# A change to a kernel

A Trainium2 kernel in Tile. Each change is traced through the code before it is run; then its result is given, and at the end why.

## The inputs

From the reference program:

~~~python
D_MODEL = 1024
BATCH = 1
SEQ = 256
DEPTH = 2
N_NSA_HEADS = 8
N_NSA_KV = 2
NSA_GROUP = N_NSA_HEADS // N_NSA_KV
N_SB_HEADS = 4
N_FOX_HEADS = 4
HEAD_DIM = D_MODEL // (N_NSA_HEADS + N_SB_HEADS + N_FOX_HEADS)
MIX_WIDTH = (N_NSA_HEADS + N_SB_HEADS + N_FOX_HEADS) * HEAD_DIM
ROPE_DIM = HEAD_DIM // 4
ROPE_THETA = 500000.0
CMP_BLOCK = 32
CMP_STRIDE = 16
CMP_HIDDEN = HEAD_DIM
SEL_BLOCK = 64
SEL_TOPK = 16
WINDOW = 512
Q_BLOCK = 128
SEL_Q_BLOCK = 32
MEM_LEN = 256
N_MEM_HEADS = 4
MEM_HEAD_DIM = 64
D_FF = 2816
CONV_WIDTH = 3
EPS = 1e-6
NSA_Q = N_NSA_HEADS * HEAD_DIM
NSA_KV = N_NSA_KV * HEAD_DIM
NSA_GATES = 3 * N_NSA_HEADS
SB_W = N_SB_HEADS * HEAD_DIM
FOX_W = N_FOX_HEADS * HEAD_DIM
IN_COLS = NSA_Q + 6 * NSA_KV + NSA_GATES + 3 * SB_W + 3 * FOX_W + N_FOX_HEADS
GRID_W = 64
CTX_LEN = 256
N_MOD = 6
DN_QK_HEADS = 8
DN_V_HEADS = 16
DN_HEAD_DIM = 128
DN_REP = DN_V_HEADS // DN_QK_HEADS
DN_KEY_W = DN_QK_HEADS * DN_HEAD_DIM
DN_CONV = 5
DN_CHUNK = 64
def setup_inputs(seed=0):
    out = dict(first_inputs(seed))
    for name, value in second_inputs(seed + 1).items():
        if name != "x":
            out[name + "_2"] = value
    return out
def setup_inputs(seed=0):
    import zlib
    import numpy as np
    out = dict(_drawn_inputs(seed))
    spreads = {}
    factors = {'norm_mix': 2.997,
     'b_forget': 3.286,
     'cmp_pe_k': 8.0,
     'norm_cross': 8.0,
     'norm_mem': 7.036,
     'conv_b': 4.113,
     'norm1_g_2': 6.154,
     'norm2_g_2': 35.747,
     'final_g_2': 7.392,
     'dn_norm_g_2': 8.0,
     'att_qn_g_2': 8.0,
     'att_kn_g_2': 8.0}
    for name, (base, spread) in spreads.items():
        noise = np.random.default_rng([zlib.crc32(name.encode()), seed]).standard_normal(out[name].shape)
        drawn = base * np.exp(spread * noise) if base else spread * noise
        out[name] = jnp.asarray(drawn.astype(out[name].dtype))
    for name, factor in factors.items():
        out[name] = (out[name] * factor).astype(out[name].dtype)
    return out
~~~

## The kernel

This version passes the check below. Parts that the changes do not touch are left out, as marked.

~~~python
import copy
import numpy as np
import concourse.bass as bass
import concourse.bacc as _bacc
import concourse.tile as tile
from concourse import mybir
from concourse._compat import with_exitstack
from concourse.bass_utils import run_bass_kernel_spmd
F32 = mybir.dt.float32
F32R = mybir.dt.float32r
I32 = mybir.dt.int32
U32 = mybir.dt.uint32
# ... lines 13 to 15 left out
PSUM = bass.MemoryType.PSUM
DRAM = bass.MemoryType.DRAM
D = 1024
S = 256
# ... lines 20 to 44 left out
def make_consts():
# ... lines 46 to 60 left out
    half = 8
# ... lines 62 to 64 left out
    for tt in range(2):
        sl = slice(tt * 128, tt * 128 + 128)
# ... lines 67 to 85 left out
    row, col = (t // 64).astype(f), (t % 64).astype(f)
# ... lines 87 to 89 left out
    for tt in range(2):
        sl = slice(tt * 128, tt * 128 + 128)
# ... lines 92 to 95 left out
    for nm, c in (("cst0", base), ("cst1", c1), ("cst2", c2), ("cst3", c3), ("cst4", c4)):
        o, parts = 0, []
# ... lines 98 to 106 left out
        self.parts, self.offs, self.n = [], {}, 0
# ... lines 108 to 114 left out
def first_layout(a):
# ... lines 116 to 148 left out
    for i in range(2):
        w2.append(np.concatenate([a["cmp_wk2"][i], a["cmp_wk2"][i], a["cmp_wv2"][i]], 1))
# ... lines 151 to 196 left out
    E.beside, E.due, E.rate, E.paced = steps, 0, rate, paced
# ... lines 198 to 207 left out
def weave(main, fill, a, b, E=None):
    t = 0
    for _ in main:
        t += a
        while t >= b:
            t -= b
            if E is None or E.last is None:
                next(fill, None)
            else:
                with E.tc.issue_after(E.last):
                    next(fill, None)
def drain(*gens):
    for g in gens:
        for _ in g:
# ... lines 222 to 225 left out
def setup(ctx, tc, aps, voffs):
    E = Env()
    E.nc, E.tc, E.a, E.voffs = tc.nc, tc, aps, voffs
    E.ctx = ctx
    nc = tc.nc
    E.cp = ctx.enter_context(tc.tile_pool(name="const", bufs=1))
    E.wp = E.ps = E.nb = E.wu = None
    E.sp = SPL
    E.cst, E.xps = {}, {}
    E.beside, E.due, E.rate, E.last, E.paced, E.first = None, 0, 0, None, 0, None
    load_const(E, E.cp, "cst0")
    E.ones = E.cp.tile([128, 128], F32, name="ones")
    nc.vector.memset(E.ones, 1.0)
    E.mhalf = E.cp.tile([128, 16], F32, name="mhalf")
    nc.gpsimd.memset(E.mhalf, -0.5)
    E.ident = C(E, "ident")
    E.vec = {}
    E.evn = 0
# ... lines 244 to 247 left out
    E.cst[name] = t
# ... lines 249 to 257 left out
    E.vec[pk] = t
def wtile(E, ap, off, kt, width):
    out = []
    per = max(1, E.wu // width)
# ... lines 262 to 272 left out
class psum:
    def __init__(self, E, name, **tags):
        self.E, self.tags, self.c = E, tags, E.tc.tile_pool(name=name + "ps", bufs=1, space=PSUM)
    def __enter__(self):
        self.old = self.E.ps, self.E.nb
        self.E.ps, self.E.nb = self.c.__enter__(), self.tags
    def __exit__(self, *e):
        self.c.__exit__(*e)
        self.E.ps, self.E.nb = self.old
class phase:
    def __init__(self, E, name, wb, side=None, wu=1024, **tags):
        self.wu = wu
        self.E, self.tags, self.name, self.wb, self.side = E, tags, name, wb, side
    def __enter__(self):
        E = self.E
        self.old = (E.ps, E.wp, E.nb, E.wu)
        self.c1 = E.tc.tile_pool(name=self.name + "ps", bufs=1, space=PSUM, side=self.side)
        self.c2 = E.tc.tile_pool(name=self.name + "wt", bufs=self.wb, side=self.side)
        E.wp, E.wu = self.c2.__enter__(), self.wu
        if self.tags:
            E.ps, E.nb = self.c1.__enter__(), self.tags
    def __exit__(self, *e):
        E = self.E
# ... lines 296 to 298 left out
        E.ps, E.wp, E.nb, E.wu = self.old
def bank(E, tag, name):
    ps, n = E.xps.get(tag) or (E.ps, E.nb[tag])
    return ps.tile([128, 512], F32, name=name, tag=tag, bufs=n)
def acc(E, name="acc"):
    return bank(E, "acc" if "acc" in E.nb else "ps", name)
def pst(E, name="ps"):
    return bank(E, "ps" if "ps" in E.nb else "S", name)
def acc2(E):
    return [acc(E), bank(E, "o" if "o" in E.nb else "acc", "acc")]
def mm(E, out, lhsT, rhs, start, stop):
    return E.nc.tensor.matmul(out, lhsT=lhsT, rhs=rhs, start=start, stop=stop)
def evac(E, out, in_):
    E.evn += 1
    if E.evn % 2:
        E.nc.scalar.copy(out, in_)
    else:
        E.nc.vector.tensor_copy(out, in_)
# ... lines 317 to 324 left out
def rstd(E, pool, x, n, w, name):
    nc = E.nc
    ss = pool.tile([128, n], F32, name=name + "ss", tag="ss")
    for t in range(n):
        dve = t % 2 and w == D
        sq = pool.tile([128, w], F32, name=name + "sq", **(dict(tag="xn", bufs=2) if dve else dict(tag="sq")))
# ... lines 331 to 336 left out
def norm_T(E, pool, x, gain, name, shift=None, tag=None, side=None):
    hT = pool.tile([128, 8, 256], F32, name=name, tag=tag or "hT")
    with E.tc.tile_pool(name=name + "n", bufs=1, side=side) as tmp:
        norm_T_(E, tmp, x, gain, name, shift, hT)
    return hT
def norm_T_(E, pool, x, gain, name, shift, hT):
# ... lines 343 to 345 left out
    for t in range(2):
# ... lines 347 to 351 left out
        xn.append(y)
    for c in range(8):
        if c % 2 == 0:
            p = pst(E)
# ... lines 356 to 382 left out
def lin_cols_(E, hT, ap, off, nt, fn):
    for t in range(nt):
        w = wtile(E, ap, off + t * D * 128, 8, 128)
        o = acc(E)[:, 0:256]
# ... lines 387 to 393 left out
def split(E, P, src, i):
# ... lines 395 to 397 left out
    l = P.tile([128, 512], F32R, name="sl", tag="l")[:, :n]
# ... lines 399 to 401 left out
    else:
        nc.scalar.copy(h, src)
    eng = nc.vector if lo else nc.gpsimd
    E.pin = eng.tensor_tensor(out=l, in0=src, in1=h.bitcast(F32), op=ALU.subtract).ins
    return h, l
def split_x(E, P, hT, name, xs=None, nb=0):
# ... lines 408 to 411 left out
    for k in range(n):
# ... lines 413 to 415 left out
        else:
            nc.scalar.copy(hi, hT[:, k])
# ... lines 418 to 423 left out
def lin_rows_split(E, P, xs, w, width, fn):
    p = [acc(E) for _ in range(2)]
# ... lines 426 to 437 left out
def lin_cols_split(E, P, xs, ap, off, nt, fn, tag="acc", nb=0, xf=None):
    nc = E.nc
    k0 = 4 if xf is not None else 0
    for t in range(nt):
        p = bank(E, tag, "acs")
# ... lines 443 to 457 left out
        if nb:
            s = P.tile([128, 256], F32, name="ssum", tag="s", bufs=2)
            nc.scalar.copy(s[:, nb:256], p[:, 256:512 - nb])
            nc.scalar.copy(s[:, 0:nb], p[:, 512 - nb:512])
# ... lines 462 to 465 left out
def softmax_pairs(E, pool, jobs, causal, scale):
# ... lines 467 to 470 left out
    def products(job):
        S_ = [bank(E, "S", "S"), bank(E, "S", "S")]
# ... lines 473 to 478 left out
    for ji, job in enumerate(jobs):
# ... lines 480 to 483 left out
        for g in range(2):
# ... lines 485 to 515 left out
            t = bank(E, "pt", "PTp")
# ... lines 517 to 519 left out
            nc.scalar.copy(pt[:, :n], t[:, :n])
# ... lines 521 to 535 left out
def cross_kv(E, PK, PM, i, memT_d):
# ... lines 537 to 543 left out
    lin_cols(E, mT, a["w_mk"], i * D * 256, 2, lambda t, p: evac(E, kmT[:, t], p))
    w = wtile(E, a["w_mv"], i * D * 256, 8, 256)
    lin_rows(E, mT, w, 256, lambda tt, p: evac(E, vm[:, tt], p))
    return kmT, vm
def first_layer(E, i, x, memT_d):
# ... lines 549 to 553 left out
    with tc.tile_pool(name=f"fl{i}", bufs=1) as P1:
# ... lines 555 to 570 left out
        def f1(tt, p):
            nc.vector.tensor_copy(qk[:, tt, 512:896], p[:, :384])
            for g in range(2):
                nc.scalar.copy(dup[:, tt, 2 + g],
                               p[:, 384 + g * 64:448 + g * 64][:, None, :].to_broadcast([128, 2, 64]))
        def f2(tt, p):
            evac(E, vr[:, tt, :512], p)
        def f3(tt, p):
            evac(E, vr[:, tt, 512:768], p[:, :256])
            nc.vector.tensor_copy(gl[:, tt], p[:, 256:284])
        w1, w2 = [], []
        for kv in range(2):
            t = E.wp.tile([128, 1024], F32, name=f"cw1{kv}", tag="w")
            nc.scalar.dma_start(t, a["cw1"][i * 2 + kv])
            w1.append(t)
# ... lines 586 to 604 left out
        for b in range(0, 6, 2):
            p = pst(E)
# ... lines 607 to 611 left out
            evac(E, qkT[:, b:b + 2].rearrange("p a b -> p (a b)"), p)
        kd = PQ.tile([128, 4, 256], F32, name="kd")
        for b in range(2):
            p = pst(E)
# ... lines 616 to 621 left out
            nc.scalar.copy(kd[64:128, 2 * b:2 * b + 2, 0:255], pv[64:128, :, 1:256])
        kb = PQ.tile([128, 2, 16, 30], F32, name="kb")
        hid_ps = acc(E, "hid")
# ... lines 625 to 639 left out
        p = pst(E)
# ... lines 641 to 652 left out
        pT = pst(E)
        for tt in range(2):
            p = pst(E)
# ... lines 656 to 672 left out
        evac(E, ptc, pT[:120, 0:256])
        class Nsa(Job):
# ... lines 675 to 677 left out
            def begin(self):
                j = self.j
                if self.br == 0:
                    Nsa.o[j] = o = bank(E, "o", "o")[:, :256]
# ... lines 682 to 692 left out
            def end(self):
                if self.br == 1:
                    evac(E, oT[:, self.j], Nsa.o[self.j])
        softmax_pairs(E, WK, [Nsa(j, br) for j in range(4) for br in range(2)], True, 1.0)
# ... lines 697 to 713 left out
        p = pst(E)
# ... lines 715 to 720 left out
        p2 = pst(E)
# ... lines 722 to 724 left out
        T, L, Z = [], [], []
        for hh in range(4):
            pr, g = hh // 2, hh % 2
            z = bank(E, "S", "Z")
# ... lines 729 to 736 left out
            nc.scalar.copy(at, z[:, :384])
            T.append(t1)
            Z.append(at)
# ... lines 740 to 743 left out
        for hh in range(4):
# ... lines 745 to 750 left out
            zi = bank(E, "S", "Zi")
# ... lines 752 to 754 left out
            zs.append(zi)
        for hh in range(4):
# ... lines 757 to 763 left out
            if g == 0:
                o = bank(E, "o", "o")[:, :256]
            pv_mm(E, o[g * 64:g * 64 + 64], lambda kb: vr[:, kb, 256 + hh * 64:320 + hh * 64], at, True, True, True)
            tick(E, 5)
            if g:
                evac(E, oT[:, 4 + pr], o)
        class Fox(Job):
            def __init__(self, pr):
                self.pr = pr
            def begin(self):
                self.o = bank(E, "o", "o")[:, :256]
# ... lines 775 to 785 left out
            def end(self):
                evac(E, oT[:, 6 + self.pr], self.o)
        softmax_pairs(E, WK, [Fox(pr) for pr in range(2)], True, 1.0)
# ... lines 789 to 797 left out
    with tc.tile_pool(name=f"fc{i}", bufs=1) as P1, tc.tile_pool(name=f"fcw{i}", bufs=2) as WK:
        hT = norm_T(E, P1, x, vec(f"norm_cross{i}"), "hcr")
        qT = P1.tile([128, 2, 256], F32, name="qT")
        lin_cols(E, hT, a["w_mq"], i * D * 256, 2, lambda t, p: evac(E, qT[:, t], p))
        oT = P1.tile([128, 2, 256], F32, name="oTc")
        class Cross(Job):
            def __init__(self, pr):
                self.pr = pr
            def begin(self):
                self.o = bank(E, "o", "o")[:, :256]
# ... lines 808 to 813 left out
            def end(self):
                evac(E, oT[:, self.pr], self.o)
        softmax_pairs(E, WK, [Cross(pr) for pr in range(2)], False, 0.125)
# ... lines 817 to 823 left out
    with tc.tile_pool(name=f"ff{i}", bufs=1) as P1, tc.tile_pool(name=f"ffw{i}", bufs=3) as WK, \
            tc.tile_pool(name=f"ffs{i}", bufs=FB) as PU:
        hT = norm_T(E, P1, x, vec(f"norm_ffn{i}"), "hff")
        xs = split_x(E, P1, hT, "xs")
        cw = [vec(f"conv_w{i}_{t}") for t in range(3)]
        cb = vec(f"conv_b{i}")
        aT = P1.tile([128, 2, 22, 256], F32R, name="aT")
        for t in range(22):
            cv = []
            def conv(half, o):
                ct = t + 22 * half
                u = WK.tile([128, 256], F32, name="cv", tag=f"cv{half}")
# ... lines 836 to 840 left out
                cv.append(u)
# ... lines 842 to 845 left out
            nc.scalar.copy(aT[:, 0, t], cv[0])
            nc.vector.tensor_tensor(out=aT[:, 1, t], in0=cv[0], in1=aT[:, 0, t].bitcast(F32), op=ALU.subtract)
        for n in range(2):
# ... lines 849 to 861 left out
            for tt in range(2):
                sl = x[tt][:, n * 512:n * 512 + 512]
                nc.vector.tensor_tensor(out=sl, in0=sl, in1=y[tt], op=ALU.add)
def bcast_row(E, pool, ap, n, name):
    t = pool.tile([128, n], F32, name=name)
    E.nc.scalar.dma_start(t, bass.AP(tensor=ap.tensor, offset=ap.offset, ap=[[0, 128], [1, n]]))
# ... lines 868 to 873 left out
def load_rows(E, pool, ap, name):
    x = []
    for t in range(2):
        xt = pool.tile([128, D], F32, name=f"{name}{t}")
        E.nc.scalar.dma_start(xt, ap[t * 128:t * 128 + 128])
        x.append(xt)
    return x
def first_block(E, pool, dram):
    nc, tc, a = E.nc, E.tc, E.a
    x = load_rows(E, pool, a["x"], "x")
    with tc.tile_pool(name="fb", bufs=1) as PB:
# ... lines 885 to 888 left out
        with tc.tile_pool(name="mem", bufs=1) as PM:
            memT = PM.tile([128, 8, 256], F32, name="memT")
            m = []
            for t in range(2):
                mt = PM.tile([128, D], F32, name=f"m{t}")
                nc.scalar.dma_start(mt, a["mem"][t * 128:t * 128 + 128])
                m.append(mt)
# ... lines 896 to 898 left out
            for c in range(0, 8, 2):
                p = pst(E)
# ... lines 901 to 904 left out
                evac(E, memT[:, c:c + 2].rearrange("p a b -> p (a b)"), p)
# ... lines 906 to 908 left out
        with tc.tile_pool(name="ffn", bufs=1) as PF:
# ... lines 910 to 912 left out
    return E.cp.tile([128, 48, 2], F32, name=f"ada{i}")
def ada(E, i, t, chunks, side=None):
    nc = E.nc
    b = V(E, "vec2", f"ab{i}")
    with E.tc.tile_pool(name=f"ada{i}{chunks[0]}", bufs=1, side=side) as P:
        for c in chunks:
            w = wtile(E, E.a["ada_w"], i * D * 6144 + c * D * 512, 8, 512)
            p = acc(E)
# ... lines 921 to 924 left out
            nc.scalar.copy(r, p[:, 0:128])
            q = pst(E)
# ... lines 927 to 931 left out
def ada_gain(E, t, par, st, g, name):
    nc = E.nc
    o = E.cp.tile([128, 8], F32, name=name)
    nc.vector.scalar_tensor_tensor(out=o, in0=t[:, (par + 1) * 8:(par + 2) * 8, st], scalar=1.0, in1=g,
                                   op0=ALU.add, op1=ALU.mult)
    sh = E.cp.tile([128, 8], F32, name=name + "s")
    nc.vector.tensor_copy(sh, t[:, par * 8:par * 8 + 8, st])
    return o, sh
def ada_row(E, pool, t, par, st, name):
    row = pool.tile([128, D], F32, name=name)
    for h in range(2):
        p = pst(E)
        for c in range(4):
            col = t[:, par * 8 + h * 4 + c, st:st + 1]
            mm(E, p[:, c * 128:c * 128 + 128], col.to_broadcast([128, 128]), E.ident, True, True)
        evac(E, row[:, h * 512:h * 512 + 512], p)
    return row
CH_TILE = (0, 1, 1, 0)
POS = (0, 2, 3, 1)
def dn_gates(E, P1, hT, side=None):
    nc, tc, a = E.nc, E.tc, E.a
    vec = lambda n: V(E, "vec2", n)
    G_ = Env()
    for n in ("beta", "nbeta", "bdec", "neG", "eGs", "g", "G"):
        setattr(G_, n, P1.tile([128, 4, 16], F32, name=n))
    G_.egl = P1.tile([128, 4, 2, 16], F32, name="egl")
    beta, g, G = G_.beta, G_.g, G_.G
    with tc.tile_pool(name="dng", bufs=1, side=side) as PA:
# ... lines 960 to 969 stand in the diff
            for half in range(2):
                dr = (half + s // 2) % 2
                sl = slice(half * 64, half * 64 + 64)
                o = CH_TILE[s] * 64 + dr * 32
                nc.vector.tensor_copy(beta[sl, s], p[sl, o:o + 16])
                nc.vector.tensor_copy(gr[sl, s], p[sl, o + 16:o + 32])
        nc.scalar.activation(beta, beta, AF.Sigmoid)
        nc.vector.tensor_scalar(G_.nbeta, beta, -1.0, None, op0=ALU.mult)
        dtb = vec("dtb").rearrange("p (s h) -> p s h", s=2)
        al = PA.tile([128, 2, 16], F32, name="al")
# ... lines 980 to 990 left out
        p = pst(E)
# ... lines 992 to 1004 left out
        for s in range(4):
            for half in range(2):
                dr = (half + s // 2) % 2
                o = 192 + half * 64 + s * 16
                nc.scalar.activation(G_.egl[:, s, dr], p[:, o:o + 16], AF.Exp)
# ... lines 1010 to 1013 left out
class banks:
    def __init__(self, E, name, side, **tags):
        self.E, self.name, self.side, self.tags = E, name, side, tags
    def __enter__(self):
        E = self.E
        self.c = E.tc.tile_pool(name=self.name, bufs=1, space=PSUM, side=self.side)
        ps = self.c.__enter__()
        E.xps = {t: (ps, n) for t, n in self.tags.items()}
    def __exit__(self, *e):
        self.c.__exit__(*e)
        self.E.xps = {}
def deltanet(E, x, A, B, gate, St_d, fresh, nm, side=None, late=None):
    nc, tc = E.nc, E.tc
    with tc.tile_pool(name=nm + "p", bufs=1, side=side) as P1:
        load_const(E, P1, "cst2")
        hT = norm_T(E, P1, x, A, "hdn", shift=B, side=side)
        with tc.tile_pool(name=nm + "s", bufs=1, side=side) as PS, tc.tile_pool(name=nm + "w", bufs=2, side=side) as WK, \
                tc.tile_pool(name=nm + "g", bufs=2, side=side) as PG, \
                tc.tile_pool(name=nm + "d", bufs=1, space=DRAM) as PD:
            dn_groups(E, P1, x, gate, St_d, fresh, hT, PG, PS, WK, PD, side, late)
def dn_groups(E, P1, x, gate, St_d, fresh, hT, PG, PS, WK, PD, side, late):
# ... lines 1035 to 1037 left out
    def proj(gi, res):
        kq = PG.tile([128, 4, 4, 2, 64], F32, name="kq")
        krow = PG.tile([128, 2, 4, 128], F32, name="krow")
        vrow = PG.tile([128, 2, 8, 128], F32, name="vrow")
        res.extend((kq, krow, vrow))
# ... lines 1043 to 1045 left out
    def proj_(parts, kq, krow, vrow):
        for kind, cidx in parts:
            st = {}
            def fconv(t, p):
                ct = cidx * 4 + t
# ... lines 1051 to 1055 left out
                                                   in1=u[:, os], op0=ALU.mult, op1=ALU.add)
                xs = WK.tile([128, 256], F32, name="cvs")
                uv = u.rearrange("p (c t) -> p c t", c=4)
                xv = xs.rearrange("p (c t) -> p c t", c=4)
                nc.scalar.activation(xv[:, 0:2], uv[:, 0::3], AF.Silu)
                nc.scalar.activation(xv[:, 2:4], uv[:, 1:3], AF.Silu)
                if kind >= 2:
                    pt = pst(E)
                    nc.tensor.transpose(pt[:, 0:128], xs[:, 0:128], E.ident)
                    nc.tensor.transpose(pt[:, 128:256], xs[:, 128:256], E.ident)
                    evac(E, vrow[:, :, (kind - 2) * 4 + t], pt[:, 0:256].rearrange("p (a d) -> p a d", a=2))
# ... lines 1067 to 1073 stand in the diff
                ss = WK.tile([128, 2, 4], F32, name="cvr")
                for ti in range(2):
                    for j in range(4):
                        sq = WK.tile([128, 128], F32, name="cvq")
                        nc.scalar.activation(sq, st[ti][:, j * 128:j * 128 + 128], AF.Square,
                                             accum_out=ss[:, ti, j:j + 1])
                ss = rsqrt(E, WK, ss, 1.0, "l2")
                if kind == 0:
                    nc.vector.tensor_scalar(ss, ss, 128.0 ** -0.5, None, op0=ALU.mult)
                s0 = 1 - kind
                for ti in range(2):
                    rows = krow[:, ti] if kind else WK.tile([128, 4, 128], F32, name="qrow", bufs=1)
                    nc.vector.tensor_tensor(out=rows, in0=st[ti].rearrange("p (j d) -> p j d", j=4),
                                            in1=ss[:, ti, :, None].to_broadcast([128, 4, 128]), op=ALU.mult)
                    pt = pst(E)
# ... lines 1089 to 1091 left out
                    nc.scalar.copy(kq[:, :, 2 * ti, s0], pv[:, :, 0])
                    nc.vector.tensor_copy(kq[:, :, 2 * ti + 1, 1 - s0], pv[:, :, 1])
            yield from lin_cols_(E, hT, a["dn_w_in"], cidx * D * 512, 4, fconv)
    def decay(gi, res):
# ... lines 1096 to 1098 left out
        for s in range(4):
            sg = s // 2
            U = C(E, f"U{sg}")
            p = pst(E)
            for hh in range(8):
                h = gi * 8 + hh
                for half in range(2):
                    sl = slice(half * 64, half * 64 + 64)
                    mm(E, p[sl, hh * 64:hh * 64 + 64], G_.g[sl, s, h:h + 1].to_broadcast([64, 64]),
                       U[sl, half * 64:half * 64 + 64], True, True)
# ... lines 1109 to 1113 left out
        for sg in range(2):
            sl = slice(2 * sg, 2 * sg + 2)
            nc.scalar.activation(N[:, sl], N[:, sl], AF.Exp)
# ... lines 1117 to 1120 left out
    def mats(gi, kq, res):
# ... lines 1122 to 1125 left out
        hs = slice(gi * 8, gi * 8 + 8)
        for ti, (cl, ch) in enumerate(((0, 1), (2, 3))):
            p = pst(E)
            for h in range(4):
                o = h * 128
                mm(E, p[0:64, o:o + 128], kq[:, h, cl, 0], kq[:, h, cl].rearrange("p a t -> p (a t)"), True, True)
                mm(E, p[64:128, o:o + 64], kq[:, h, ch, 1], kq[:, h, ch, 1], True, True)
                mm(E, p[64:128, o + 64:o + 128], kq[:, h, ch, 1], kq[:, h, ch, 0], True, True)
            evac(E, kk[:, ti].rearrange("p h n -> p (h n)"), p)
# ... lines 1135 to 1138 left out
        for s in range(4):
            ti, sg = CH_TILE[s], s // 2
            kv = kk[:, ti]
# ... lines 1142 to 1144 left out
            nc.vector.tensor_tensor(out=N[:, s], in0=N[:, s],
                                    in1=G_.nbeta[:, s, hs, None].to_broadcast([128, 8, 64]), op=ALU.mult)
# ... lines 1147 to 1172 left out
        T = Nm
# ... lines 1174 to 1177 left out
        nc.scalar.dma_start(mf(dT)[0:64], Tf[0:64])
        nc.scalar.dma_start(mf(dT)[64:128], Rf[64:128])
        Tc = PS.tile([128, 4, 8, 32], F32, name="Tc", bufs=1)
        for s in range(4):
            for half in range(2):
                dr = (half + s // 2) % 2
                for b in range(2):
                    r0 = half * 64 + b * 32
                    nc.sync.dma_start(Rc[r0:r0 + 32, s, :, b * 32:b * 32 + 32],
                                      dR[dr, s, :, b].rearrange("h j i -> j h i"))
                    if b == dr:
# ... lines 1189 to 1212 stand in the diff
        St = PS.tile([128, 2, 8, 128], F32, name="St")
        std = St_d.rearrange("p (d h e) -> p d h e", d=2, h=16)[:, :, gi * 8:gi * 8 + 8]
        if not fresh:
            nc.sync.dma_start(St, std)
        for s in range(4):
            ti, sg = CH_TILE[s], s // 2
            zero = fresh and s == 0
            last = s == 3 and not fresh
            for qh in range(4):
                tick(E, 4)
                yield
                hs = slice(2 * qh, 2 * qh + 2)
                gh = slice(gi * 8 + 2 * qh, gi * 8 + 2 * qh + 2)
                ov = ob[:, ti, hs]
                X = vrow[:, ti, hs]
                if not zero:
# ... lines 1229 to 1236 stand in the diff
                            mm(E, o[r:r + 64].rearrange("p h e -> p (h e)"), kq[:, qh, POS[c], sl],
                               St[:, dr, hs].rearrange("p h e -> p (h e)"), True, True)
                    for e in range(2):
                        h = gi * 8 + 2 * qh + e
                        nc.vector.scalar_tensor_tensor(out=X[:, e], in0=kx[:, e], scalar=G_.neG[:, s, h:h + 1],
                                                       in1=vrow[:, ti, 2 * qh + e], op0=ALU.mult, op1=ALU.add)
                    qs = ov if sg == 0 else WK.tile([128, 2, 128], F32, name="qs")
                    for e in range(2):
                        h = gi * 8 + 2 * qh + e
                        nc.scalar.mul(qs[:, e], qx[:, e], G_.eGs[:, s, h:h + 1])
                    if sg:
                        nc.gpsimd.tensor_tensor(out=ov, in0=ov, in1=qs, op=ALU.add)
                pb = bank(E, "tx", "tx")
                pv, po = (pb[:, j * 256:j * 256 + 256].rearrange("p (h e) -> p h e", h=2) for j in range(2))
                for e in range(2):
                    for half in range(2):
                        r = half * 64
                        mm(E, pv[r:r + 64, e], Rc[r:r + 64, s, 2 * qh + e], X[r:r + 64, e], True, True)
                vn = WK.tile([128, 2, 128], F32, name="vn")
                for e in range(2):
                    nc.scalar.mul(vn[:, e], pv[:, e], G_.beta[:, s, gi * 8 + 2 * qh + e:gi * 8 + 2 * qh + e + 1])
                if not last:
                    vd = WK.tile([128, 2, 128], F32, name="vd")
                    nc.vector.tensor_tensor(out=vd, in0=pv, in1=G_.bdec[:, s, gh, None].to_broadcast([128, 2, 128]),
                                            op=ALU.mult)
                for e in range(2):
                    for half in range(2):
                        r, ro = half * 64, (1 - half) * 64
                        mm(E, po[ro:ro + 64, e], qkT[r:r + 64, s, 2 * qh + e], vn[r:r + 64, e], True, True)
                if zero:
                    nc.scalar.copy(ov, po)
                else:
# ... lines 1269 to 1287 stand in the diff
        sz = PS.tile([128, 8, 256], F32, name="sz")
        res.append(sz)
        for hg in range(2):
            yield from lin_cols_(E, hT, a["dn_w_in"], (8 + gi * 2 + hg) * D * 512, 4,
                     lambda t, p: nc.scalar.activation(sz[:, hg * 4 + t], p, AF.Silu))
    def zproj2(res, xo, wo):
        sz = PS.tile([128, 8, 256], F32, name="sz")
        res.append(sz)
        for k in range(0, 8, 4):
            x2, src = xo[k // 4], hT[:, k:k + 4]
            nc.scalar.copy(x2[:, :, 0:256], src)
            nc.gpsimd.tensor_tensor(out=x2[:, :, 256:512], in0=src, in1=x2[:, :, 0:256].bitcast(F32), op=ALU.subtract)
        for t in range(8):
# ... lines 1301 to 1303 left out
            nc.scalar.copy(h, w)
            nc.gpsimd.tensor_tensor(out=l, in0=w, in1=h.bitcast(F32), op=ALU.subtract)
            p = acc(E)[:, 0:256]
# ... lines 1307 to 1313 left out
    def output(gi, ob, sz, xo, ws_):
        ob, sz = ob[0], sz[0]
        for hg in range(2):
            for tt in range(2):
                o = ob[:, tt, hg * 4:hg * 4 + 4]
                r = rstd(E, WK, [o[:, e] for e in range(4)], 4, 128, "on")
                pt = pst(E)
# ... lines 1321 to 1324 left out
                for j, c in enumerate(((3, 0), (2, 1))[tt]):
                    sl = (slice(None), slice(hg * 4, hg * 4 + 4), slice(c * 64, c * 64 + 64))
                    nc.vector.scalar_tensor_tensor(out=sz[sl], in0=pv[:, :, j * 64:j * 64 + 64], scalar=vec("dng"),
                                                   in1=sz[sl], op0=ALU.mult, op1=ALU.mult)
                if tt:
                    src = sz[:, hg * 4:hg * 4 + 4]
                    x2 = PG.tile([128, 4, 512], F32R, name="xo", tag=("vrow", "qkT")[hg])
                    xo.append(x2)
                    nc.scalar.copy(x2[:, :, 0:256], src)
# ... lines 1334 to 1336 left out
        for n in range(2):
            w = wtile(E, a["dn_w_out"], (n * 2 + gi) * D * 512, 8, 512)
            def fo(tt, p):
                y = WK.tile([128, 512], F32, name="yo", bufs=1)
                nc.vector.tensor_tensor(out=y, in0=p, in1=g1[:, n * 512:n * 512 + 512], op=ALU.mult)
                sl = x[tt][:, n * 512:n * 512 + 512]
                nc.vector.tensor_tensor(out=sl, in0=sl, in1=y, op=ALU.add)
            if n == 0:
                wo = [PG.tile([128, 2, 2, 512], F32R, name="wo", tag=t) for t in (("kq", "Rc", "kq", "Rc") if gi else ("kq", "Rc"))]
# ... lines 1346 to 1348 left out
            for k in range(8):
                if k % 2 == 0:
                    ws = wo[(n * 4 + k // 2) % len(wo)]
                    for j in range(2):
                        nc.scalar.copy(ws[:, 0, j], w[k + j])
# ... lines 1354 to 1367 left out
    da, db, pa, pb, za, zb, oa, ob, g1, xo, wo = ([] for _ in range(11))
# ... lines 1369 to 1372 left out
    E.first = None
# ... lines 1374 to 1391 left out
def peer_route(E, P, PI, WK, i, lin, done):
# ... lines 1393 to 1412 left out
    for cidx in range(4):
        q = PI.tile([128, 4, 256], F32, name="pq", bufs=2)
        lin(a["peer_wq"], i * D * 2048 + cidx * D * 512, 4, lambda t, p: evac(E, q[:, t], p))
        for tt in range(2):
            p = pst(E)
            for t in range(4):
                mm(E, p[:, t * 128:t * 128 + 128], q[:, t, tt * 128:tt * 128 + 128], skT[:, cidx * 4 + t], True, True)
            nc.scalar.copy(sc[tt][:, cidx * 4:cidx * 4 + 4].rearrange("p a b -> p (a b)"), p)
        drain(top(0, range(cidx * 4, cidx * 4 + 4)))
    yield
    for tt in range(2):
# ... lines 1424 to 1442 left out
        for c in range(2):
# ... lines 1444 to 1463 left out
            idf.append(r)
# ... lines 1465 to 1477 left out
def peer_prep(E, x, A, B, h_d, ix_d, gt_d, ixT):
    nc, tc = E.nc, E.tc
    def done(t, idx, gate, idf):
        nc.sync.dma_start(ix_d[t * 128:t * 128 + 128], idx)
        nc.sync.dma_start(gt_d[t * 128:t * 128 + 128], gate.rearrange("p h a -> p (h a)"))
        if t == 0:
            xf = WK.tile([128, 128], F32, name="xf")
            nc.vector.tensor_copy(xf, idx)
            p = pst(E)
            nc.tensor.transpose(p[:, 0:128], xf, E.ident)
            nc.vector.tensor_copy(ixT, p[:, 0:128])
    with phase(E, "pq", 1, side="right", acc=1, ps=1), tc.tile_pool(name="cp", bufs=1, side="right") as P, \
            tc.tile_pool(name="pcw", bufs=2, side="right") as WK:
        with phase(E, "pqw", 4, side="right"), tc.tile_pool(name="cpi", bufs=1, side="right") as PI:
            hT = norm_T(E, PI, x, A, "hp", shift=B, side="right")
            for t in range(2):
                for c in range(0, 8, 4):
                    p = pst(E)
# ... lines 1496 to 1498 left out
                    evac(E, h, p)
# ... lines 1500 to 1530 left out
def gather_sum_pe(E, P, R, s, ixT, co_d, y_d):
# ... lines 1532 to 1534 left out
    p = bank(E, "gy", "gy")
    nc.tensor.transpose(p[:, 0:16], cr, E.ident[0:16, 0:16])
    nc.scalar.copy(cT, p[:, 0:16])
    for t in range(0, 16, 4):
        gs = []
        for j in range(4):
# ... lines 1541 to 1544 left out
            gs.append(g)
            if j < 3:
                yield
        for n in range(2):
            p = bank(E, "gy", "gy")
# ... lines 1550 to 1552 left out
            nc.scalar.copy(gs[0][:, n * 512:n * 512 + 512], p)
        nc.sync.dma_start(y_d[s * 16 + t:s * 16 + t + 4], gs[0][0:128:32])
        yield
class Few:
    def __init__(self, E, P, R, nb, h_d, D_):
        self.E, self.P, self.R, self.n, self.nb, self.h_d = E, P, R, nb // 16, nb, h_d
# ... lines 1559 to 1571 left out
        self.E.nc.gpsimd.indirect_dma_start(out=g, out_offset=None, in_=self.E.a[tab],
                                            in_offset=bass.IndirectOffsetOnAxis(ap=self.ix[:, s, k:k + 1], axis=0))
        return g
    def steps(self, z):
# ... lines 1576 to 1588 left out
        for s in range(self.n):
            y = self.P.tile([128, D], F32, name=f"fy{s}")
            yield from gather_sum(self.E, self.R, self.ix[:, s], self.c[:, s], y)
            self.y.append(y)
    def finish(self, WK, x, g2):
        E, nc, nb = self.E, self.E.nc, self.nb
        p = bank(E, "gp", "yf")[:, 0:8 * nb].rearrange("p (c t) -> p c t", c=8)
# ... lines 1596 to 1600 left out
        for n in range(2):
            cs = slice(n * 512, n * 512 + 512)
            p = bank(E, "gp", "yT")[0:nb]
# ... lines 1604 to 1606 left out
class Dense:
    def __init__(self, E, P, i, x, few):
        self.E, self.i, self.few = E, i, few
# ... lines 1610 to 1612 left out
        self.left, self.at = 128, {}
        self.sl = P.tile([128, 4, 256], F32, name="sl")
        self.iota = P.tile([128, 128], F32, name="iota")
        E.nc.gpsimd.iota(self.iota, pattern=[[1, 128]], base=0, channel_multiplier=0,
                         allow_small_or_imprecise_dtypes=True)
    def prep(self, P, PU, nm):
        E, nc, tc = self.E, self.E.nc, self.E.tc
        with tc.tile_pool(name=nm + "w", bufs=2) as WK:
            fl = lambda t: t.rearrange("p h a -> p (h a)")
            lin = lambda *z: lin_cols_split(E, PU, self.xs, *z, tag="y", nb=self.nb, xf=self.xf)
            def done(t, idx, gate, idf):
                if t == 0 and self.few:
                    self.few.route(idx, gate)
                p = pst(E)
                for j, src in enumerate((idf[0], idf[1], gate)):
                    nc.tensor.transpose(p[:, j * 128:j * 128 + 128], fl(src), E.ident)
                nc.scalar.copy(self.sl[:, 0:3, t * 128:t * 128 + 128], p[:, 0:384].rearrange("p (j t) -> p j t", j=3))
                nc.scalar.mul(self.sl[:, 3, t * 128:t * 128 + 128], p[:, 256:384], -1.0)
# ... lines 1631 to 1633 left out
    def up(self, c, PU, n):
        E, nc, a = self.E, self.E.nc, self.E.a
        T, o1 = self.T, 2 * self.T
        p = bank(E, "y", "au")
        us = []
        for o in (4, 0):
            ut = E.wp.tile([128, 512], F32, name="ut", tag="w")
            nc.sync.dma_start(ut, a["peer_ut"][self.i, c, :, o:o + 4].rearrange("p k e -> p (k e)"))
            us.append(ut)
# ... lines 1643 to 1656 left out
        if self.nb:
            nc.scalar.copy(cf, p[:, T:o1])
# ... lines 1659 to 1668 left out
    def spread(self, WK, t, n):
        E, nc = self.E, self.E.nc
# ... lines 1671 to 1673 left out
        col = lambda j, k: self.sl[:, j, t + k:t + k + 1]
# ... lines 1675 to 1678 left out
        nc.vector.tensor_tensor(out=R, in0=self.iota[:, None, :].to_broadcast([128, 4, 128]),
                                in1=self.sl[:, 0, t:t + 4, None].to_broadcast([128, 4, 128]), op=ALU.is_equal)
        p = bank(E, "gp", "gp")
# ... lines 1682 to 1685 left out
        for h in range(2):
# ... lines 1687 to 1691 left out
            if m < 64:
                nc.scalar.copy(g[:, :, m:64], ph[:, :, m:64])
# ... lines 1694 to 1705 left out
    def down(self, PV, n, cs):
        E, nc, a = self.E, self.E.nc, self.E.a
        T = self.T
        first, last = self.left == 128, self.left == len(cs)
        if first:
            self.y = [bank(E, "y", "y")[:, 0:2 * T] for _ in range(4)]
        self.left = self.left - len(cs) or 128
        for c in cs:
# ... lines 1714 to 1718 left out
            end = last and c == cs[-1]
            if c % FD == FD - 1:
                for k in range(4):
                    mm(E, self.y[k][:, 0:T], vt[:, k * 128:k * 128 + 128], g, False, end)
                continue
            gs = PV.tile([128, 2, T], F32R, name="gs", bufs=4)
            nc.scalar.copy(gs[:, 0], g)
# ... lines 1726 to 1731 left out
    def finish(self, P, n, x, g2):
        E, nc, nb, T = self.E, self.E.nc, self.nb, self.T
# ... lines 1734 to 1742 left out
        for t in (1, 0):
            p = bank(E, "gp", "yT")
# ... lines 1745 to 1747 left out
def peer_in(E, x, A, B, nm, nb, h_d):
    Pc = E.tc.tile_pool(name=nm + "s", bufs=1, side="right")
    P = Pc.__enter__()
    with psum(E, nm + "q", ps=4), E.tc.tile_pool(name=nm + "l", bufs=1) as PL:
        hT = norm_T(E, P, x, A, "hp", shift=B)
        xs = split_x(E, P, hT[:, 4:8], "xs", nb=nb)
        if nb:
            h = PL.tile([nb, 8, 128], F32, name="hrow")
            for c in range(0, 8, 4):
                p = pst(E)
                for j in range(4):
                    E.nc.tensor.transpose(p[0:nb, j * 128:j * 128 + 128], hT[:, c + j, 0:nb], E.ident)
                evac(E, h[:, c:c + 4].rearrange("p c d -> p (c d)"), p[0:nb])
            E.nc.sync.dma_start(h_d[0:nb], h.rearrange("p c d -> p (c d)"))
    return Pc, (hT, xs)
def lat_peer(E, i, Pc, xf, g2, nm, out, h_d=None, beside=None, mid=None):
    nc, tc = E.nc, E.tc
    nb = NB[i]
    T = 256 - nb
    with psum(E, nm, **DPS), tc.tile_pool(name=nm + "x", bufs=1) as PW, \
            tc.tile_pool(name=nm + "b", bufs=GB) as PB, tc.tile_pool(name=nm + "d", bufs=1, space=DRAM) as PD:
# ... lines 1769 to 1771 left out
        M = Dense(E, PW, i, xf, few)
        with tc.tile_pool(name=nm + "G", bufs=1) as PG:
            M.G = [PG.tile([128, 64, T], F32, name="G0")]
            with tc.tile_pool(name=nm + "r", bufs=1) as P:
# ... lines 1776 to 1782 left out
            if beside is not None:
                wait(M.sl[:, 0, 255:256])
# ... lines 1785 to 1788 left out
            with tc.tile_pool(name=nm + "H", bufs=1) as PH:
                M.G.append(PH.tile([128, 64, T], F32, name="G1"))
                drain(ups)
                with tc.tile_pool(name=nm + "k", bufs=2) as WK:
# ... lines 1793 to 1826 left out
DPS = dict(acc=1, ps=1, gp=2, y=4)
# ... lines 1828 to 1833 left out
    two = lambda t: t.rearrange("p (d two) -> p d two", two=2)
# ... lines 1835 to 1838 left out
def head_norm(E, WK, src, nh, dst):
# ... lines 1840 to 1842 left out
    for tt in range(2):
        r = WK.tile([128, nh, 128], F32, name="hrw", bufs=2)
        nc.scalar.copy(r.rearrange("p h d -> p (h d)"), src[tt])
# ... lines 1846 to 1848 left out
        rows.append(r)
# ... lines 1850 to 1866 left out
def heads_T(E, y, nh, dst):
    pt = pst(E)
    for h in range(nh):
        E.nc.tensor.transpose(pt[:, h * 128:h * 128 + 128], y[:, h], E.ident)
    evac(E, dst, pt[:, :nh * 128].rearrange("p (h t) -> p h t", h=nh))
def ctx_keys(E, PK, g2, A, B, xc_d, yc_d, kn):
# ... lines 1873 to 1875 left out
    with tc.tile_pool(name="ck", bufs=1) as P1, phase(E, "ckp", 4):
        with tc.tile_pool(name="cx", bufs=1) as PX:
# ... lines 1878 to 1885 left out
        p = [bank(E, "gp", "kv") for _ in range(2)]
# ... lines 1887 to 1889 left out
        for tt in range(2):
            evac(E, v[:, tt], p[tt][:, 256:512])
# ... lines 1892 to 1898 left out
def attention(E, xl, A, B, g1, kc, vc):
    nc, tc, a = E.nc, E.tc, E.a
    with tc.tile_pool(name="atp", bufs=1) as P, tc.tile_pool(name="atw", bufs=2) as WK, \
            tc.tile_pool(name="ats", bufs=4) as PU:
# ... lines 1903 to 1906 left out
        with tc.tile_pool(name="ath", bufs=1) as PH:
            hT = norm_T(E, PH, xl, A, "hat", shift=B)
            split_x(E, P, hT, "xs", xs)
        def rows(n, nh, gcs, dst):
            w = wtile(E, a["att_w_in"], n * D * 512, 8, 512)
            p = []
            lin_rows_split(E, PU, xs, w, 512, lambda tt, q: p.append(q))
            if n == 2:
                for tt in range(2):
                    evac(E, v[:, tt], p[tt][:, 256:512])
# ... lines 1917 to 1924 left out
        def logits(h):
            S_ = []
            for tt in range(2):
                s = bank(E, "S", "S")
# ... lines 1929 to 1931 left out
                S_.append(s)
            return S_
        nxt = logits(0)
        for h in range(8):
# ... lines 1936 to 1940 left out
            for tt in range(2):
# ... lines 1942 to 1950 left out
                t = pst(E)
                for kb in range(4):
                    nc.tensor.transpose(t[:, kb * 128:kb * 128 + 128], p[:, kb * 128:kb * 128 + 128], E.ident)
                evac(E, pt[:, :, tt * 128:tt * 128 + 128], t.rearrange("p (k q) -> p k q", k=4))
            o = acc(E, "o")[:, 0:256]
            for kb in range(4):
                mm(E, o, (vc, v)[kb // 2][:, kb % 2, g * 128:g * 128 + 128], pt[:, kb], kb == 0, kb == 3)
            nc.scalar.copy(os[:, h, 0:256], o)
            nc.vector.tensor_tensor(out=os[:, h, 256:512], in0=o, in1=os[:, h, 0:256].bitcast(F32), op=ALU.subtract)
        for n in range(2):
            w = wtile(E, a["att_w_out"], n * D * 512, 8, 512)
            def fo(tt, p):
                y = WK.tile([128, 512], F32, name="yo")
                sl = xl[tt][:, n * 512:n * 512 + 512]
                nc.vector.tensor_tensor(out=y, in0=p, in1=g1[:, n * 512:n * 512 + 512], op=ALU.mult)
                nc.vector.tensor_tensor(out=sl, in0=sl, in1=y, op=ALU.add)
# ... lines 1967 to 1969 left out
    E.cs = E.cp.tile([128, 8, 32], F32, name="cs")
# ... lines 1971 to 1974 left out
def build(ctx, tc, aps, out, voffs):
    E = setup(ctx, tc, aps, voffs)
    nc, a = E.nc, aps
    vec = lambda n: V(E, "vec2", n)
    load_vec(E, E.cp, "vec2")
    second_cond(E)
    dram = ctx.enter_context(tc.tile_pool(name="spill", bufs=1, space=DRAM))
    St_d = dram.tile([128, 4096], F32, name="St_d")
    xc_d, hc_d, yc_d, x_d, hl_d = (dram.tile([256, D], F32, name=n + "_d") for n in ("xc", "hc", "yc", "x", "hl"))
    ix_d, gt_d, co_d = (dram.tile([256, 128], t, name=n + "_d") for n, t in (("ix", I32), ("gt", F32), ("co", F32)))
# ... lines 1985 to 1991 stand in the diff
    PC = PCc.__enter__()
    with phase(E, "pc", 4, side="right", **DNB), \
            tc.tile_pool(name="stc", bufs=1, side="right") as PS:
        xc = load_rows(E, PC, a["ctx"], "xc")
        m0 = ada_tile(E, 0)
        drain(ada(E, 0, m0, range(4), side="right"))
        A, B = ada_gain(E, m0, 0, 1, vec("n10"), "a1c")
        def gate(res):
            yield from ada(E, 0, m0, range(4, 12), side="right")
            res.append(ada_row(E, PS, m0, 2, 1, "g1c"))
        deltanet(E, xc, A, B, gate, St_d, True, "dc", side="right")
# ... lines 2003 to 2005 left out
    F = copy.copy(E)
    def gathers():
# ... lines 2008 to 2013 left out
        G = copy.copy(F)
# ... lines 2015 to 2017 left out
        with tc.tile_pool(name="ga", bufs=GA, side="right") as R:
            sums = chain(*(lambda s=s: gather_sum_pe(G, PB, R, s, ixT, co_d, yc_d) for s in range(8 - NL)))
            for s in range(16):
                for k, _ in enumerate(gather_dot(G, PB, R, s, ix, gt, hc_d, co_d)):
# ... lines 2022 to 2030 left out
    with tc.tile_pool(name="xres", bufs=1) as PX:
        with phase(F, "pf", 8, acc=1, o=1, S=4):
# ... lines 2033 to 2036 left out
        with phase(E, "pl", 4, **DNB), tc.tile_pool(name="stl", bufs=1) as PS:
            m1 = ada_tile(E, 1)
            def gate(res):
                yield from ada(E, 1, m1, range(12))
                res.append(ada_row(E, PS, m0, 2, 0, "g1l"))
            def late(col):
                nc.vector.tensor_scalar(z, col, 0.0, 0.0, op0=ALU.is_ge, op1=ALU.mult)
                nc.vector.tensor_scalar(ix, ix, z, None, op0=ALU.add)
                for s in range(8 - NL, 8):
                    y = R.tile([128, D], F32, name="y", bufs=1)
                    yield from gather_sum(E, R, ix[:, s - 8 + NL], c[:, s - 8 + NL], y)
                    for n in range(2):
                        p = pst(E)
                        mm(E, p[0:16], C(E, "sets")[:, 48:64], y[:, n * 512:n * 512 + 512], True, True)
                        evac(E, y[0:16, n * 512:n * 512 + 512], p[0:16])
# ... lines 2052 to 2080 left out
    def rows():
        x.extend(load_rows(E, ctx.enter_context(tc.tile_pool(name="xlast", bufs=1, side="right")), x_d, "x1"))
        att.append(tc.tile_pool(name="attk", bufs=1, side="right"))
        att.append(att[0].__enter__())
        return x
    def keys():
        with tc.tile_pool(name="ckn", bufs=1) as P:
# ... lines 2088 to 2093 left out
    with tc.tile_pool(name="attg", bufs=1) as PA, phase(E, "pz", 8, S=4, acc=2, ps=2):
# ... lines 2095 to 2105 left out
    with tc.tile_pool(name="fin", bufs=1) as P:
# ... lines 2107 to 2110 left out
def kernel(**inputs):
# ... lines 2112 to 2120 left out
    for k, v in L.items():
# ... lines 2122 to 2124 left out
        aps[k] = nc.dram_tensor(n, v.shape, mybir.dt.from_np(v.dtype), kind="ExternalInput").ap()
    out = nc.dram_tensor("out_0_dram", (S, D), F32, kind="ExternalOutput").ap()
# ... lines 2127 to 2130 left out
~~~

## The check

Each version is built for the chip and then run in the instruction-level simulator with its race detector on. The run must end, and the outputs must be finite and agree with the reference within bounds. A version can fail by a data race, a semaphore race, a deadlock, NaN or inf, wrong values, a read of memory that it has not written, or a refusal by the build. The simulator fills memory that was never written with NaN and refuses most reads of bytes that still belong to an earlier tile. Tile gives a tile its slot at its first write; tiles of one tag take their slots in the order in which the code first writes them, while other ready work may be reordered; a deadlock over slots is found when the kernel is built.

## Change 1, to the kernel above

~~~diff
--- before.py
+++ after.py
@@ -960,10 +960,10 @@
         w = wtile(E, a["dn_w_in"], 12 * D * 512, 8, 64)
         p = acc(E)
         for ti in range(2):
-            for half in range(2):
-                c = (0, 3, 1, 2)[ti * 2 + half]
-                o = p[half * 64:half * 64 + 64, ti * 64:ti * 64 + 64]
-                for k in range(8):
+            for k in range(8):
+                for half in range(2):
+                    c = (0, 3, 1, 2)[ti * 2 + half]
+                    o = p[half * 64:half * 64 + 64, ti * 64:ti * 64 + 64]
                     mm(E, o, hT[:, k, c * 64:c * 64 + 64], w[k], k == 0, k == 7)
         gr = PA.tile([128, 4, 16], F32, name="gr")
         for s in range(4):
@@ -1067,7 +1067,7 @@
                     return
                 for ti in range(2):
                     if t == 0:
-                        st[ti] = pst(E) if cidx % 2 else bank(E, ("kq", "tx", "su", "ps")[2 * kind + ti], "st")
+                        st[ti] = bank(E, ("kq", "tx", "su", "su")[2 * kind + ti], "st")
                     nc.tensor.transpose(st[ti][:, t * 128:t * 128 + 128], xs[:, ti * 128:ti * 128 + 128], E.ident)
                 if t < 3:
                     return
@@ -1189,24 +1189,28 @@
                         nc.scalar.dma_start(Tc[r0:r0 + 32, s], dT[dr, s, :, b].rearrange("h j i -> j h i"))
         res[:] = qkT, Rc, N, Tc
     def mats2(Rc, N, Tc):
-        for s in range(4):
+        for s0 in range(2):
             p = bank(E, "sx" if "sx" in E.nb else "ps", "zt")
             zt = WK.tile([128, 8, 32], F32, name="zt")
-            for half in range(2):
-                dr = (half + s // 2) % 2
-                rj = half * 64 + dr * 32
-                ri = half * 64 + (1 - dr) * 32
-                cj, ci = dr * 32, (1 - dr) * 32
-                for h in range(8):
+            parts = []
+            for s in (s0, s0 + 2):
+                for half in range(2):
+                    dr = (half + s // 2) % 2
+                    parts.append((s, half * 64 + dr * 32, half * 64 + (1 - dr) * 32, (1 - dr) * 32))
+            for h in range(8):
+                for s, rj, ri, ci in parts:
                     i = mm(E, p[ri:ri + 32, h * 32:h * 32 + 32], N[rj:rj + 32, s, h, ci:ci + 32],
                            Tc[rj:rj + 32, s, h], True, True).ins
                     E.first = E.first or i
-                evac(E, zt[ri:ri + 32].rearrange("p h n -> p (h n)"), p[ri:ri + 32, 0:256])
-                for h in range(8):
+            evac(E, zt.rearrange("p h n -> p (h n)"), p[:, 0:256])
+            yield
+            for h in range(8):
+                for s, rj, ri, ci in parts:
                     mm(E, p[rj:rj + 32, 256 + h * 32:288 + h * 32], zt[ri:ri + 32, h],
                        Rc[ri:ri + 32, s, h, ci:ci + 32], True, True)
+            for s, rj, ri, ci in parts:
                 evac(E, Rc[rj:rj + 32, s, :, ci:ci + 32], p[rj:rj + 32, 256:512].rearrange("p (h n) -> p h n", n=32))
-                yield
+            yield
     def scan(gi, res, kq, krow, vrow, qkT, Rc):
         ob = PS.tile([128, 2, 8, 128], F32, name="ob", tag="N" if gi else "ob", bufs=1)
         res.append(ob)
@@ -1229,8 +1233,8 @@
                     kqb = bank(E, "kq", "kq")
                     X = WK.tile([128, 2, 128], F32, name="X")
                     kx, qx = (kqb[:, j * 256:j * 256 + 256].rearrange("p (h e) -> p h e", h=2) for j in range(2))
-                    for sl in range(2):
-                        for dr in range(2):
+                    for dr in range(2):
+                        for sl in range(2):
                             c = s if dr == 0 else 3 - s
                             r = sl * 64
                             o = (kx, qx)[(sl + dr + sg) % 2]
@@ -1269,19 +1273,20 @@
                     nc.vector.tensor_tensor(out=ov, in0=po, in1=ov, op=ALU.add)
                 if last:
                     continue
+                pS = [bank(E, "su", "su")[:, 0:256] for _ in range(2)]
                 for dr in range(2):
                     r = ((dr + sg) % 2) * 64
-                    pS = bank(E, "su", "su")
-                    E.last = mm(E, pS[:, 0:256], krow[r:r + 64, ti, qh], vd[r:r + 64].rearrange("p h e -> p (h e)"),
+                    E.last = mm(E, pS[dr], krow[r:r + 64, ti, qh], vd[r:r + 64].rearrange("p h e -> p (h e)"),
                                 True, True).ins
+                for dr in range(2):
                     if zero:
-                        nc.scalar.copy(St[:, dr, hs].rearrange("p h e -> p (h e)"), pS[:, 0:256])
+                        nc.scalar.copy(St[:, dr, hs].rearrange("p h e -> p (h e)"), pS[dr])
                         continue
                     for e in range(2):
                         h = 2 * qh + e
                         nc.vector.scalar_tensor_tensor(
                             out=St[:, dr, h], in0=St[:, dr, h], scalar=G_.egl[:, s, dr, gi * 8 + h:gi * 8 + h + 1],
-                            in1=pS[:, e * 128:e * 128 + 128], op0=ALU.mult, op1=ALU.add)
+                            in1=pS[dr][:, e * 128:e * 128 + 128], op0=ALU.mult, op1=ALU.add)
         if fresh:
             nc.sync.dma_start(std, St)
     def zproj(gi, res):
@@ -1985,7 +1990,7 @@
     def store(d, x):
         for t in range(2):
             nc.sync.dma_start(d[t * 128:t * 128 + 128], x[t])
-    DNB = dict(acc=2, ps=3, kq=1, tx=1, su=1)
+    DNB = dict(acc=2, ps=2, kq=1, tx=1, su=2)
     PBc = tc.tile_pool(name="bg", bufs=1, side="right")
     PB = PBc.__enter__()
     PCc = tc.tile_pool(name="ctxp", bufs=1, side="right")
~~~

### Trace

1. Hunks in order.
 - `dn_gates`: the `k` loop moves outside the `half` loop. It touches one `acc` bank, with outputs `p[half*64.., ti*64..]`.
 - `fconv`: `st[ti]` always takes tags kq, tx (kind 0) or su, su (kind 1). The `cidx % 2` branch to `pst` is gone.
 - `mats2`: two `s` values share one `ps` bank and one `zt`, with a yield in the middle.
 - `scan`, `kqb`: the `dr` and `sl` loops are swapped.
 - `scan`, state update: two `su` tiles are written, then both are read.
 - `DNB`: ps 3 to 2, su 1 to 2.

2. Bank total. Before: 2+3+1+1+1 = 8. After: 2+2+1+1+2 = 8. Each tile is [128,512] F32, 2 KiB per partition, so the eight banks are exactly used and space closes.

3. `dn_gates`. Does interleaving two open groups in one bank lose a partial sum? For ti=0, k=0, half 0 starts on partitions 0-63 and half 1 on 64-127. The Trainium skill's PSUM page says the clearing start covers the bank times the written quadrants. Half 1's start therefore clears quadrants 2 and 3 only, while half 0 lives in 0 and 1. At ti=1 the starts clear bits of columns whose sums are complete; bits go, data stays. The `c` values are 0, 3 and then 1, 2, as before. The sums are intact.

4. `mats2`, geometry for s0=0.
 - s=0, half 0: dr=0, rj=0, ri=32, ci=32.
 - s=0, half 1: dr=1, rj=96, ri=64, ci=0.
 - s=2, half 0: dr=1, rj=32, ri=0, ci=0.
 - s=2, half 1: dr=0, rj=64, ri=96, ci=32.
 The four `ri` cover 32, 64, 0, 96 and the four `rj` cover 0, 96, 32, 64. Every quadrant of `p[:, 0:256]` is written before the full evacuation, so no NaN enters `zt`. s0=1 gives the same pattern for s=1 and 3.

5. `mats2`, PE writes from different row tiles. Quadrant 32 is written first from row tile 0 (part 0), then in the second product by the part with rj=32, whose ri is 0: the same row tile. Quadrant 0 is written from row tile 32 both times; 64 and 96 pair likewise. Concurrent products go to different quadrants. The measured collision is for one bank and one quadrant, so that case does not arise here. The second product waits on `zt`, hence on the first evacuation.

6. `mats2`, operands. The second product reads `Rc[ri.., s, h, ci..]`, and the final evacuations write `Rc[rj.., s, :, ci..]`: disjoint rows for each s. `zt` is [128, 8, 32], so its flattened 256 columns match. There were 4×2 = 8 yields before and there are 2×2 = 4 now. One `ps` slot is held over a yield, leaving one of two; visible users such as `pt` and `late` release their tile within their own step. `decay` and `mats` are partly left out, but their printed uses are short.

7. `kqb` swap. With sg=0 the four products are (sl,dr) = (0,0) to kx rows 0-63, (1,0) to qx rows 64-127, (0,1) to qx rows 0-63, (1,1) to kx rows 64-127. The regions are distinct, each with start and stop True. Only the order changes.

8. State update. `pS` lists two tiles of tag su, with two slots. For dr=0 and 1 the rows of `krow` and `vd` follow `r` as before, and `pS[dr]` is [128,256], fitting both the copy and the `e*128` slices. Both are read before the next step's pair needs the slots. Legal by itself.

9. `st` tags. For kinds 0 and 1, which projection took the removed branch? `dn_w_in` columns give q in blocks 0-1 (8 heads of 128 = 1024 columns = two blocks of 512) and k in blocks 2-3, so `cidx % 2` equals `gi`. The old code used kq/tx/su for group 0, before any scan runs, and `ps` for group 1. The PG pool holds `kq`, `krow` and `vrow` with bufs=2, which lets group 1's projection live beside group 0's scan. The lines that schedule the generators (1354-1391) are left out, so the pairing cannot be read directly.

10. What follows if `proj(1)` is woven with `scan(0)`? `st[1]` of kind 0 is first written at t=0 under tag tx, one slot. It stays live until t=3, when the Square activations and the `rows` product read it. `lin_cols_` is a generator, so steps of the scan can be traced in between. Each scan step does `pb = bank(E, "tx", "tx")`, whose first write comes after `st[1]`'s and must wait for its release.

11. Can the release come? `weave` traces each fill step under `with E.tc.issue_after(E.last)`. `E.last` is the last PE state product of the scan, and the edge binds every PE instruction of the fill. Take scan step j, fill t=0, scan step j+1, fill t=1. `pb` at j+1 waits for `st[1]`. `E.last` at j+1 reads `vd`, which reads `pv` in `pb`, so it waits too. The transpose at t=1 must follow that `E.last`, and `st[1]` is released only after t=3. The chain is t=1 transpose → `E.last`(j+1) → `pb` → `st[1]` release → t=3 transpose and its readers → the t=1 accesses: a cycle.

12. Does a spare slot break it? kq and tx still have one slot each. For kind 1, su has two, but `st[0]` and `st[1]` take both, and `E.last` itself writes su. In the old code these `st` tiles sat in ps, which the scan's visible lines never use, so no cycle existed. Four projection tiles falling wholly inside one scan interval would avoid it, as would running `proj(1)` entirely before `scan(0)`, for instance beside `mats(0)`. The left-out lines decide which.

13. Weighing. Steps 3 to 8 close on arithmetic. The one open risk is tag sharing between group 1's `st` and the scan. The old parity split is hard to explain unless the two overlap, and the ordering edge then turns slot sharing into a cycle found at build. The forecast is a deadlock over the kq/tx/su slots, with a real chance of passing if the hidden schedule finishes the q and k projections first.

Verdict before the run: it deadlocks (chance of passing: 42 in 100).

### Result

The version passed the check. It also gave the right result on a Trainium2 chip.

## Why change 1 passed

A near version failed with a data race:

~~~text
PsumBankConflict: PSUM bank conflict (core 0): PE WRITE(su_1754) and the earlier PE WRITE(su_1754) both use PSUM bank 7, partitions 0-31, and nothing orders them: the earlier instruction is PE instruction #789 and engine PE is only synchronized with PE instructions through #759. PSUM collision: two Tensor Engine matmuls from different row tiles (stationary operands at SBUF partitions 0 and 64, tiling mode 64x128) write the same PSUM bank quadrant (partitions 0-127 and 0-127) without ordering. The PE array runs different row tiles of one tiling mode concurrently; on trn2 this is NRT error 1004 (PSUM_COLLISION) at 4 or more fp32 columns per matmul and silently wrong sums at 1-2 columns.
[cut]
~~~

From that version to this one:

~~~diff
--- before.py
+++ after.py
@@ -1068,5 +1068,5 @@
                 for ti in range(2):
                     if t == 0:
-                        st[ti] = pst(E) if cidx % 2 else bank(E, ("kq", "tx", "su", "ps")[2 * kind + ti], "st")
+                        st[ti] = bank(E, ("kq", "tx", "su", "su")[2 * kind + ti], "st")
                     nc.tensor.transpose(st[ti][:, t * 128:t * 128 + 128], xs[:, ti * 128:ti * 128 + 128], E.ident)
                 if t < 3:
@@ -1274,18 +1274,18 @@
                 if last:
                     continue
-                pS = bank(E, "su", "su").rearrange("p (d n) -> p d n", d=2)
+                pS = [bank(E, "su", "su")[:, 0:256] for _ in range(2)]
                 for dr in range(2):
                     r = ((dr + sg) % 2) * 64
-                    E.last = mm(E, pS[:, dr], krow[r:r + 64, ti, qh], vd[r:r + 64].rearrange("p h e -> p (h e)"),
+                    E.last = mm(E, pS[dr], krow[r:r + 64, ti, qh], vd[r:r + 64].rearrange("p h e -> p (h e)"),
                                 True, True).ins
-                if zero:
-                    nc.scalar.copy(St[:, :, hs].rearrange("p d h e -> p d (h e)"), pS)
-                    continue
                 for dr in range(2):
+                    if zero:
+                        nc.scalar.copy(St[:, dr, hs].rearrange("p h e -> p (h e)"), pS[dr])
+                        continue
                     for e in range(2):
                         h = 2 * qh + e
                         nc.vector.scalar_tensor_tensor(
                             out=St[:, dr, h], in0=St[:, dr, h], scalar=G_.egl[:, s, dr, gi * 8 + h:gi * 8 + h + 1],
-                            in1=pS[:, dr, e * 128:e * 128 + 128], op0=ALU.mult, op1=ALU.add)
+                            in1=pS[dr][:, e * 128:e * 128 + 128], op0=ALU.mult, op1=ALU.add)
         if fresh:
             nc.sync.dma_start(std, St)
@@ -1991,5 +1991,5 @@
         for t in range(2):
             nc.sync.dma_start(d[t * 128:t * 128 + 128], x[t])
-    DNB = dict(acc=2, ps=3, kq=1, tx=1, su=1)
+    DNB = dict(acc=2, ps=2, kq=1, tx=1, su=2)
     PBc = tc.tile_pool(name="bg", bufs=1, side="right")
     PB = PBc.__enter__()
~~~

The easiest place to break was the state update. The two products, for `dr` 0 and 1, read `krow[r:r + 64, ti, qh]` at `r` 0 and 64, which are two row tiles, and each writes all 128 output partitions. The PSUM page says that different row tiles must not write one bank and quadrant at the same time, and that the hardware does not arbitrate.

The near version put both products in one bank: `pS = bank(E, "su", "su").rearrange(...)`, written back to back as `pS[:, dr]`. Its message names exactly this: two PE writes to su_1754, stationary operands at partitions 0 and 64, mode 64x128, bank 7, nothing ordering them. Disjoint columns do not help.

Here `pS = [bank(E, "su", "su")[:, 0:256] for _ in range(2)]` gives each product its own tile, and live tiles never share a bank. `su=2` supplies both slots, paid for by `ps=2`, so 2+2+1+1+2 = 8 banks. When a later step reuses a slot, its write must wait for the earlier tile's readers, which themselves follow that tile's product.

Before change 1 the products shared the single `su` slot, but `bank` was called inside the `dr` loop, so the second product waited for the first tile's readers.

The trace in hindsight. The forecast of step 13 went wrong; steps 10 to 12 reason from a condition that no printed line settles. Step 9 also lists the old tags short: for kind 1 in the even blocks, `st[1]` took `ps`. Step 11 gives every fill step of `weave` the ordering edge, though the code draws it only when `E` is passed and `E.last` is set. Step 10 rests on "What follows if `proj(1)` is woven with `scan(0)`", and step 13 made that condition a forecast, arguing that the old parity split "is hard to explain unless the two overlap". PG's `bufs=2` allows an overlap; it does not show one. The cycle of step 11 needs transposes of one `st` group on both sides of a scan product, and no printed line places them so. The build's success shows that no such cycle arose; which schedule avoids it is not printed.

Step 8 checked slots and shapes, then wrote "Legal by itself" without asking about row tiles. The printed `r = ((dr + sg) % 2) * 64` with full-height `pS[dr]` shows the hazard, and the two-element list shows its closure. Step 5 had applied that very test to `mats2`, correctly. Steps 2 to 4 and 7 recount correctly.

To carry over. A slot cycle that hangs on an unshown interleaving remains a possibility, not a forecast.
